# A change to a kernel

A Trainium2 kernel in Tile for eight cores. Each change is traced through the code before it is run; then its result is given, and at the end why.

## The reference

~~~python
import jax, jax.numpy as jnp
from jax import lax
import numpy as np
D_MODEL = 1024
BATCH = 1
SEQ = 1024
DEPTH = 1
N_META = 16
GLA_HEADS = 4
GLA_DK = D_MODEL // 2
GLA_DV = D_MODEL
GLA_DKH = GLA_DK // GLA_HEADS
GLA_DVH = GLA_DV // GLA_HEADS
GLA_RANK = 16
GATE_TAU = 16.0
CHUNK = 64
META_PAD = CHUNK - N_META
CONF_CH = D_MODEL
CONF_K = 31
D_FF = 2816
FFN_K = 3
IN_WIDTHS = (GLA_DK, GLA_DK, GLA_DV, GLA_DV, GLA_RANK, 2 * CONF_CH, D_MODEL, D_MODEL)
N_IN = sum(IN_WIDTHS)
RMS_EPS = 1e-6
LN_EPS = 1e-5
kernel_name = "gla_conformer_gated_hybrid_block"
def split_points(widths):
    pts, acc = [], 0
    for w in widths[:-1]:
        acc += w
        pts.append(acc)
    return pts
def rms_norm(x, g):
    xf = x.astype(jnp.float32)
    y = xf * lax.rsqrt(jnp.mean(xf * xf, axis=-1, keepdims=True) + RMS_EPS)
    return (y * g.astype(jnp.float32)).astype(x.dtype)
def layer_norm(x, g, b):
    xf = x.astype(jnp.float32)
    mu = jnp.mean(xf, axis=-1, keepdims=True)
    var = jnp.mean(jnp.square(xf - mu), axis=-1, keepdims=True)
    y = (xf - mu) * lax.rsqrt(var + LN_EPS)
    return (y * g.astype(jnp.float32) + b.astype(jnp.float32)).astype(x.dtype)
def causal_dwconv(x, w, b):
    K, C = w.shape
    out = lax.conv_general_dilated(
        x, w[:, None, :].astype(x.dtype), window_strides=(1,), padding=[(K - 1, 0)],
        dimension_numbers=("NWC", "WIO", "NWC"), feature_group_count=C)
    return out + b.astype(x.dtype)
def gla_chunked(q, k, v, log_a):
    out_dtype = v.dtype
    q, k, v, log_a = (t.astype(jnp.float32) for t in (q, k, v, log_a))
    B, H, T, dk = q.shape
    dv = v.shape[-1]
    n = T // CHUNK
    def to_chunks(t):
        return jnp.moveaxis(t.reshape(B, H, n, CHUNK, t.shape[-1]), 2, 0)
    qc, kc, vc, ac = (to_chunks(t) for t in (q, k, v, log_a))
    mask = jnp.tril(jnp.ones((CHUNK, CHUNK), dtype=bool))[:, :, None]
    def step(S, inp):
        qi, ki, vi, ai = inp
        b = jnp.cumsum(ai, axis=-2)
        b_last = b[..., -1:, :]
        o_inter = jnp.einsum('bhck,bhkv->bhcv', qi * jnp.exp(b), S)
        diff = b[..., :, None, :] - b[..., None, :, :]
        decay = jnp.where(mask, jnp.exp(jnp.where(mask, diff, 0.0)), 0.0)
        scores = jnp.einsum('bhik,bhjk,bhijk->bhij', qi, ki, decay)
        o = o_inter + jnp.einsum('bhij,bhjv->bhiv', scores, vi)
        S_new = S * jnp.exp(b_last)[..., 0, :, None] + jnp.einsum(
            'bhck,bhcv->bhkv', ki * jnp.exp(b_last - b), vi)
        return S_new, o
    S0 = jnp.zeros((B, H, dk, dv), jnp.float32)
    _, oc = lax.scan(step, S0, (qc, kc, vc, ac))
    return jnp.moveaxis(oc, 0, 2).reshape(B, H, T, dv).astype(out_dtype)
def setup_float32(seed: int = 0) -> dict:
    key = jax.random.key(0)
    ks = jax.random.split(key, 24)
    nrm = lambda k, shape, s: jax.random.normal(k, shape, jnp.float32) * s
    return {
        "x": nrm(ks[0], (BATCH, SEQ, D_MODEL), 1.0),
        "meta_tokens": nrm(ks[1], (N_META, D_MODEL), 1.0),
        "norm_mix_g": 1.0 + nrm(ks[2], (DEPTH, D_MODEL), 0.02),
        "w_in": nrm(ks[3], (DEPTH, D_MODEL, N_IN), D_MODEL ** -0.5),
        "w_alpha_up": nrm(ks[4], (DEPTH, GLA_RANK, GLA_DK), GLA_RANK ** -0.5),
        "b_alpha": nrm(ks[5], (DEPTH, GLA_DK), 0.1),
        "gla_norm_g": 1.0 + nrm(ks[6], (DEPTH, GLA_DV), 0.02),
        "w_gla_o": nrm(ks[7], (DEPTH, GLA_DV, D_MODEL), GLA_DV ** -0.5),
        "conf_dw_w": nrm(ks[8], (DEPTH, CONF_K, CONF_CH), CONF_K ** -0.5),
        "conf_dw_b": nrm(ks[9], (DEPTH, CONF_CH), 0.02),
        "conf_ln_g": 1.0 + nrm(ks[10], (DEPTH, CONF_CH), 0.02),
        "conf_ln_b": nrm(ks[11], (DEPTH, CONF_CH), 0.02),
        "w_conf_o": nrm(ks[12], (DEPTH, CONF_CH, D_MODEL), CONF_CH ** -0.5),
        "w_out": nrm(ks[13], (DEPTH, D_MODEL, D_MODEL), D_MODEL ** -0.5),
        "norm_ffn_g": 1.0 + nrm(ks[14], (DEPTH, D_MODEL), 0.02),
        "w_up": nrm(ks[15], (DEPTH, D_MODEL, 2 * D_FF), D_MODEL ** -0.5),
        "ffn_dw_w": nrm(ks[16], (DEPTH, FFN_K, D_FF), FFN_K ** -0.5),
        "ffn_dw_b": nrm(ks[17], (DEPTH, D_FF), 0.02),
        "w_down": nrm(ks[18], (DEPTH, D_FF, D_MODEL), D_FF ** -0.5),
        "final_norm_g": 1.0 + nrm(ks[19], (D_MODEL,), 0.02),
    }
def reference_float32(x, meta_tokens, norm_mix_g, w_in, w_alpha_up, b_alpha, gla_norm_g, w_gla_o,
              conf_dw_w, conf_dw_b, conf_ln_g, conf_ln_b, w_conf_o, w_out, norm_ffn_g,
              w_up, ffn_dw_w, ffn_dw_b, w_down, final_norm_g):
    B, S, D = x.shape
    L = S + N_META
    meta = jnp.broadcast_to(meta_tokens[None].astype(x.dtype), (B, N_META, D))
    h = jnp.concatenate([meta, x], axis=1)
    pts = split_points(IN_WIDTHS)
    seq_pad = [(0, 0), (0, 0), (META_PAD, 0), (0, 0)]
    def heads(t):
        return t.reshape(B, L, GLA_HEADS, -1).transpose(0, 2, 1, 3)
    for l in range(DEPTH):
        u = rms_norm(h, norm_mix_g[l])
        proj = u @ w_in[l]
        q, k, v, r, a_lr, c_in, g_gla, g_conf = jnp.split(proj, pts, axis=-1)
        log_a = jax.nn.log_sigmoid(
            (a_lr @ w_alpha_up[l] + b_alpha[l]).astype(jnp.float32)) / GATE_TAU
        qh = jnp.pad(heads(q) * (GLA_DKH ** -0.5), seq_pad)
        kh = jnp.pad(heads(k), seq_pad)
        vh = jnp.pad(heads(v), seq_pad)
        ah = jnp.pad(heads(log_a), seq_pad)
        o = gla_chunked(qh, kh, vh, ah)[:, :, META_PAD:]
        o = rms_norm(o.transpose(0, 2, 1, 3), gla_norm_g[l].reshape(GLA_HEADS, GLA_DVH))
        o = o.reshape(B, L, GLA_DV) * jax.nn.silu(r)
        br_gla = o @ w_gla_o[l]
        c1, c2 = jnp.split(c_in, 2, axis=-1)
        c = c1 * jax.nn.sigmoid(c2)
        c = causal_dwconv(c, conf_dw_w[l], conf_dw_b[l])
        c = layer_norm(c, conf_ln_g[l], conf_ln_b[l])
        br_conf = jax.nn.silu(c) @ w_conf_o[l]
        merged = jax.nn.sigmoid(g_gla) * br_gla + jax.nn.sigmoid(g_conf) * br_conf
        h = h + merged @ w_out[l]
        u = rms_norm(h, norm_ffn_g[l])
        a, bv = jnp.split(u @ w_up[l], 2, axis=-1)
        a = causal_dwconv(a, ffn_dw_w[l], ffn_dw_b[l])
        h = h + (jax.nn.silu(a) * bv) @ w_down[l]
    h = rms_norm(h, final_norm_g)
    return h[:, N_META:]
_drawn_inputs = setup_float32
def setup_float32(seed=0):
    import zlib
    import numpy as np
    out = dict(_drawn_inputs(seed))
    spreads = {}
    factors = {'norm_mix_g': 3.497,
     'b_alpha': 3.729,
     'gla_norm_g': 8.0,
     'conf_dw_b': 19.407,
     'conf_ln_g': 59.064,
     'conf_ln_b': 64.0,
     'norm_ffn_g': 12.124,
     'ffn_dw_b': 16.78,
     'final_norm_g': 8.046}
    for name, (base, spread) in spreads.items():
        noise = np.random.default_rng([zlib.crc32(name.encode()), seed]).standard_normal(out[name].shape)
        drawn = base * np.exp(spread * noise) if base else spread * noise
        out[name] = __import__('jax').numpy.asarray(drawn.astype(out[name].dtype))
    for name, factor in factors.items():
        out[name] = (out[name] * factor).astype(out[name].dtype)
    return out
def setup_inputs():
    return {k: jnp.asarray(v).astype(jnp.bfloat16) for k, v in setup_float32(0).items()}
def reference(**inputs):
    out = reference_float32(**{k: v.astype(jnp.float32) for k, v in inputs.items()})
    return jax.tree.map(lambda v: v.astype(jnp.bfloat16), out)
~~~

## The kernel

This version passes the check below.

~~~python
import contextlib
import concourse.bass as bass
from concourse import mybir
BF = mybir.dt.bfloat16
F32 = mybir.dt.float32
AF = mybir.ActivationFunctionType
OP = mybir.AluOpType
PSUM = bass.MemoryType.PSUM
def input_shard_spec():
    return {
        "w_alpha_up": (None, None, ("core_a", "core_b")),
        "b_alpha": (None, ("core_a", "core_b")),
        "conf_dw_w": (None, None, ("core_a", "core_b", "hbm")),
        "conf_dw_b": (None, ("core_a", "core_b", "hbm")),
    }
def kernel(tc, ins, outs):
    nc = tc.nc
    out = outs[0]
    groups = [list(range(8))]
    x = ins["x"][0]
    w_in = ins["w_in"][0]
    KT = 8
    L = 1040
    NT = 130
    HT = 65
    pid = nc.sync.partition_id()
    hd = nc.sync.snap(pid >> 1)
    def after(a, b, sync=False, why="order"):
        kind = mybir.DependencyClass.Sync if sync else mybir.DependencyClass.NoSync
        tc.add_manual_dep(a.ins, b.ins.name, mybir.DependencyInfo(kind, mybir.DependencyReason.DATA), reason=why)
    with contextlib.ExitStack() as es:
        const = es.enter_context(tc.tile_pool(name="const", bufs=1))
        work = es.enter_context(tc.tile_pool(name="work", bufs=2))
        wpool = es.enter_context(tc.tile_pool(name="wp", bufs=7))
        pmm = es.enter_context(tc.tile_pool(name="pmm", bufs=4, space=PSUM))
        ptp = es.enter_context(tc.tile_pool(name="ptp", bufs=2, space=PSUM))
        pacc = es.enter_context(tc.tile_pool(name="pacc", bufs=2, space=PSUM))
        dram = es.enter_context(tc.tile_pool(name="dram", bufs=1, space=bass.MemoryType.DRAM))
        def ps_mm(shape, name="mm"):
            return pmm.tile(shape, F32, tag="mm", name=name)
        xo = const.tile([128, 1024], BF, name="xo", tag="xo")
        nc.sync.dma_start(out=xo[:], in_=x[bass.ds(pid * 128, 128), :])
        meta_sb = const.tile([16, 1024], BF, name="meta_sb", tag="mx")
        vec0 = const.tile([8, 128], BF, name="vec0")
        wtp = const.tile([128, 8, KT, 128], BF, name="wtp", tag="wtp")
        wdma_tp = []
        held = []
        def tp_w(j, col):
            wdma_tp.append(nc.sync.dma_start(out=wtp[:, j], in_=w_in[:, bass.ds(col, 128)].rearrange("(k p) c -> p k c", p=128)))
            return wtp[:, j]
        nc.scalar.dma_start(out=vec0[:], in_=ins["norm_mix_g"][0].rearrange("(m p) -> m p", p=128))
        nc.scalar.dma_start(out=meta_sb[:], in_=ins["meta_tokens"][:, :])
        wa = const.tile([128, KT, 32], BF, name="wa")
        nc.vector.memset(wa[:], 0.0)
        nc.sync.dma_start(out=wa[:, :, 0:16], in_=w_in[:, 3072:3088].rearrange("(k p) c -> p k c", p=128))
        wk = tp_w(0, hd * 128 + 512)
        wq = tp_w(1, hd * 128)
        wup = const.tile([128, 128], BF, name="wup")
        nc.vector.memset(wup[:], 0.0)
        for g in range(4):
            nc.sync.dma_start(out=wup[32 * g:32 * g + 16, :], in_=ins["w_alpha_up"][0])
        vec2 = const.tile([2, 128], BF, name="vec2")
        nc.sync.dma_start(out=vec2[0:1, :], in_=ins["b_alpha"][:, :])
        nc.sync.dma_start(out=vec2[1:2, :], in_=ins["conf_dw_b"][:, :])
        wv = tp_w(2, pid * 128 + 1024)
        held.append(wdma_tp[-1])
        wc2 = tp_w(3, pid * 128 + 3088 + 1024)
        wc1 = tp_w(4, pid * 128 + 3088)
        cwj = const.tile([36, 4, 128], BF, name="cwj")
        nc.vector.memset(cwj[:], 0.0)
        for s in range(4):
            nc.sync.dma_start(out=cwj[5 - s:36 - s, s, :], in_=ins["conf_dw_w"][0])
        vecs = const.tile([128, 128], BF, name="vecs")
        nc.vector.memset(vecs[:], 0.0)
        r0 = 0
        for nm, rows in (("gla_norm_g", 8), ("conf_ln_g", 8), ("conf_ln_b", 8),
                         ("norm_ffn_g", 8), ("ffn_dw_w", 66), ("ffn_dw_b", 22)):
            src = ins[nm]
            if nm == "ffn_dw_w":
                src = src[0].rearrange("k (m p) -> (k m) p", p=128)
            else:
                src = src[0].rearrange("(m p) -> m p", p=128)
            nc.sync.dma_start(out=vecs[r0:r0 + rows, :], in_=src)
            r0 += rows
        hal = dram.tile([16, 1024], BF, name="hal")
        nc.sync.dma_start(out=hal[0:2, :], in_=ins["meta_tokens"][14:16, :])
        nc.sync.dma_start(out=hal[2:16, :].rearrange("(j t) d -> j t d", t=2),
                            in_=x[0:896, :].rearrange("(j q) d -> j q d", q=128)[:, 126:128, :])
        wr = tp_w(6, pid * 128 + 2048)
        wgc = tp_w(5, pid * 128 + 6160)
        wgg = tp_w(7, pid * 128 + 5136)
        ident = const.tile([128, 128], BF, name="ident")
        nc.gpsimd.memset(ident[:], 1.0)
        nc.gpsimd.affine_select(out=ident[:], in_=ident[:], compare_op=OP.is_equal, fill=0.0, base=0,
                                pattern=[[-1, 128]], channel_multiplier=1)
        mhalf = const.tile([128, 8], F32, name="mhalf")
        nc.gpsimd.memset(mhalf[:], -0.5)
        eps6 = const.tile([128, 1], F32, name="eps6")
        nc.gpsimd.memset(eps6[:], 1e-6)
        one1 = const.tile([128, 1], F32, name="one1")
        nc.gpsimd.memset(one1[:], 1.0)
        tri = const.tile([128, 128], BF, name="tri")
        nc.gpsimd.memset(tri[:], 1.0)
        nc.gpsimd.affine_select(out=tri[:], in_=tri[:], compare_op=OP.is_ge, fill=0.0, base=0,
                                pattern=[[1, 128]], channel_multiplier=-1)
        nc.gpsimd.memset(tri[0:64, 64:128], 0.0)
        resm = const.tile([128, L], BF, name="resm")
        nc.vector.memset(resm[:], 1.0)
        nc.vector.memset(resm[:, 0:1], 0.0)
        nc.vector.memset(resm[:, 16::64], 0.0)
        ones = const.tile([128, 128], BF, name="ones")
        nc.vector.memset(ones[:], 1.0)
        pre6 = nc.scalar.preload_act_table_set("natural_log_exp_and_others")
        wz = const.tile([128, 512], BF, name="wz", tag="aS")
        nc.vector.memset(wz[:], 0.0)
        wzp = ps_mm([128, 512], name="wzp")
        for i in range(9):
            nc.tensor.matmul(wzp[:], lhsT=wz[:, 0:128], rhs=wz[:], start=True, stop=True)
        pv0 = ptp.tile([128, 8], BF, tag="tp", name="pv0")
        nc.tensor.transpose(pv0[:], vec0[:], ident[0:8, 0:8])
        gmix = const.tile([128, 8], F32, name="gmix")
        nc.vector.tensor_copy(gmix[:], pv0[:])
        usend = [const.tile([128, 512], BF, name=f"us{h}") for h in range(2)]
        uX = [const.tile([128, 8, 512], BF, name=f"uX{h}", tag=f"uX{h}") for h in range(2)]
        uM = const.tile([128, KT, 16], BF, name="uM")
        def xtile(src, n, dst):
            ss = work.tile([128, 1], F32, name="ss", bufs=3)
            junk = work.tile([128, 1024], BF, name="junk", bufs=1)
            after(nc.scalar.activation(junk[0:n, :], src, AF.Square, accum_out=ss[0:n, :]), pre6)
            rs = work.tile([128, 1], F32, name="rs", bufs=3)
            after(nc.scalar.activation(rs[0:n, :], ss[0:n, :], AF.Ln, scale=1.0 / 1024, bias=eps6[0:n, :]), pre6)
            after(nc.scalar.activation(rs[0:n, :], rs[0:n, :], AF.Exp, scale=-0.5), pre6)
            xd = work.tile([128, 128], BF, name="xd", bufs=3)
            nc.vector.tensor_scalar(out=xd[0:n, 0:n], in0=ident[0:n, 0:n], scalar1=rs[0:n, :], scalar2=None, op0=OP.mult)
            for h in range(2):
                pt = (ptp, pacc)[h].tile([128, 4, 128], F32, tag=("tp", "acc")[h], name="pt")
                for k in range(4):
                    nc.tensor.matmul(pt[:, k, 0:n], lhsT=src[:, 512 * h + 128 * k:512 * h + 128 * k + 128], rhs=xd[0:n, 0:n],
                                     start=True, stop=True)
                if h == 0 or n == 16:
                    last = nc.vector.tensor_tensor(out=dst[h], in0=pt[:, :, 0:n],
                                                   in1=gmix[:, 4 * h:4 * h + 4].unsqueeze(2).to_broadcast([128, 4, n]), op=OP.mult)
                else:
                    for k in range(4):
                        last = nc.scalar.mul(dst[h][:, k, :], pt[:, k, 0:n], gmix[:, 4 + k:5 + k])
            return last
        def gather(dst, src, name):
            with tc.collective(replica_groups=groups, shared_outs=[dst[:]], sems=1, stream=name) as cc:
                (rsem,) = cc.sems
                inc = cc.remote_dma_broadcast_einops(dst[:], src[:], remote_sem=rsem, repeat="R p f -> S p R f")
                cc.wait_inc(rsem, inc, acquire=[dst[:]])
        def ux(k, r0, r1):
            return uX[k // 4][:, r0:r1, 128 * (k % 4):128 * (k % 4) + 128]
        PIECES = [(0, 400), (400, 384), (784, 256)]
        CH = [(0, 7), (7, 13), (13, 17)]
        kS = const.tile([128, L], BF, name="kS")
        qS = const.tile([128, L], BF, name="qS")
        aS = const.tile([128, L], BF, name="aS", tag="aS")
        gS = const.tile([128, L], F32, name="gS")
        bS = const.tile([128, L], F32, name="bS")
        Eq = const.tile([128, L], BF, name="Eq")
        Ek = const.tile([128, L], BF, name="Ek")
        bm = const.tile([128, 17], F32, name="bm")
        bl = const.tile([128, 17], F32, name="bl")
        T16 = 1.0 / 16.0
        BLK = [(0, 3), (3, 6), (6, 8)]
        def proj(w, pi, m0=0, p=None, hs=(0, 1)):
            if p is None:
                p = ps_mm([128, 512])
            o = 16 - m0 if pi == 0 else 0
            r0, r1 = BLK[pi]
            if pi == 0 and 0 in hs:
                for k in range(KT):
                    nc.tensor.matmul(p[:, 0:o], lhsT=w[:, k, :], rhs=uM[:, k, m0:16], start=(k == 0), stop=(k == KT - 1))
            for h in hs:
                for k in range(4 * h, 4 * h + 4):
                    nc.tensor.matmul(p[:, o:o + 128 * (r1 - r0)], lhsT=w[:, k, :], rhs=ux(k, r0, r1), start=(k == 0), stop=(k == KT - 1))
            return p
        exps = []
        def alpha(pi):
            c0, n = PIECES[pi]
            p = pacc.tile([128, 512], F32, tag="acc", name="pal")
            r0, r1 = BLK[pi]
            o = 16 if pi == 0 else 0
            for lo in ((0, 1) if pi == 0 else (1,)):
                for r in range(2):
                    for g in range(4):
                        k = 4 * r + g
                        nc.tensor.matmul(p[32 * g:32 * g + 32, o:n] if lo else p[32 * g:32 * g + 32, 0:16], lhsT=wa[:, k, :],
                                         rhs=ux(k, r0, r1) if lo else uM[:, k, :], start=(r == 0), stop=(r == 1))
            nc.scalar.copy(aS[:, c0:c0 + n], p[:, 0:n])
        def decay(pi):
            c0, n = PIECES[pi]
            pz = ptp.tile([128, 512], F32, tag="tp", name="pz")
            nc.tensor.matmul(pz[:, 0:n], lhsT=wup[:], rhs=aS[:, c0:c0 + n], start=True, stop=True)
            nc.vector.tensor_scalar(out=gS[:, c0:c0 + n], in0=pz[:, 0:n], scalar1=balpha, scalar2=0.0, op0=OP.add, op1=OP.min)
            ab = work.tile([128, 400], F32, name="ab")
            nc.scalar.activation(ab[:, 0:n], pz[:, 0:n], AF.Abs, bias=balpha)
            after(nc.scalar.activation(ab[:, 0:n], ab[:, 0:n], AF.Exp, scale=-1.0), pre6)
            nc.scalar.activation(ab[:, 0:n], ab[:, 0:n], AF.Ln, bias=one1[:])
            nc.vector.tensor_sub(gS[:, c0:c0 + n], gS[:, c0:c0 + n], ab[:, 0:n])
            nc.vector.tensor_tensor_scan(out=bS[:, c0:c0 + n], data0=resm[:, c0:c0 + n], data1=gS[:, c0:c0 + n], initial=0.0,
                                         op0=OP.mult, op1=OP.add)
            ca, cb = CH[pi]
            e0 = c0
            if pi == 0:
                nc.gpsimd.tensor_copy(bm[:, 0:1], bS[:, 7:8])
                nc.gpsimd.tensor_copy(bl[:, 0:1], bS[:, 15:16])
                ca, e0 = 1, 16
            nch = cb - ca
            nc.gpsimd.tensor_copy(bm[:, ca:cb], bS[:, e0 + 31:e0 + 64 * nch:64])
            nc.gpsimd.tensor_copy(bl[:, ca:cb], bS[:, e0 + 63:e0 + 64 * nch:64])
            eS = gS
            if pi == 0:
                nc.vector.tensor_scalar(out=eS[:, 0:16], in0=bS[:, 0:16], scalar1=bS[:, 7:8], scalar2=None, op0=OP.subtract)
            nc.vector.tensor_tensor(out=eS[:, e0:c0 + n].rearrange("p (c t) -> p c t", t=64),
                                    in0=bS[:, e0:c0 + n].rearrange("p (c t) -> p c t", t=64),
                                    in1=bS[:, e0 + 31:e0 + 64 * nch:64].unsqueeze(2).to_broadcast([128, nch, 64]), op=OP.subtract)
            nc.vector.tensor_scalar(out=eS[:, c0:c0 + n], in0=eS[:, c0:c0 + n], scalar1=640.0, scalar2=-640.0, op0=OP.min, op1=OP.max)
            exps.append(nc.scalar.activation(Eq[:, c0:c0 + n], eS[:, c0:c0 + n], AF.Exp, scale=T16))
            exps.append(nc.scalar.activation(Ek[:, c0:c0 + n], eS[:, c0:c0 + n], AF.Exp, scale=-T16))
        def keys(pi, p=None, hs=(0, 1)):
            c0, n = PIECES[pi]
            p = proj(wk, pi, p=p, hs=hs)
            if 1 in hs:
                nc.scalar.copy(kS[:, c0:c0 + n], p[:, 0:n])
            return p
        def queries(pi, p=None, hs=(0, 1)):
            c0, n = PIECES[pi]
            p = proj(wq, pi, p=p, hs=hs)
            if 1 in hs:
                nc.scalar.mul(qS[:, c0:c0 + n], p[:, 0:n], 128 ** -0.5)
            return p
        def weigh(t_, e_, pi):
            c0, n = PIECES[pi]
            nc.vector.tensor_mul(t_[:, c0:c0 + n], t_[:, c0:c0 + n], e_[:, c0:c0 + n])
        v_sb = const.tile([128, 9, 128], BF, name="v_sb")
        def values(a, b):
            p = ps_mm([128, 4, 128])
            for i in range(a, b):
                n = 16 if i == 0 else 128
                for k in range(KT):
                    nc.tensor.matmul(p[0:n, i - a, :], lhsT=uM[:, k, :] if i == 0 else ux(k, i - 1, i)[:, 0, :], rhs=wv[:, k, :],
                                     start=(k == 0), stop=(k == KT - 1))
            nn = 16 if a == 0 else 128
            nc.scalar.copy(v_sb[0:nn, a:b, :], p[0:nn, 0:b - a, :])
        hT = const.tile([128, KT, NT], BF, name="hT")
        sched = es.enter_context(contextlib.ExitStack())
        sched.enter_context(tc.manual_schedule(engines={mybir.EngineType.PE}))
        ulast = xtile(xo[:], 128, [u[:].rearrange("p (k t) -> p k t", k=4) for u in usend])
        for d in held:
            after(d, ulast, sync=True, why="the exchange goes first")
        gather(uX[0], usend[0], "u0")
        gather(uX[1], usend[1], "u1")
        xtile(meta_sb[:], 16, [uM[:, 4 * h:4 * h + 4, :] for h in range(2)])
        pt = ptp.tile([128, 8, 128], BF, tag="tp", name="pt")
        for k in range(KT):
            nc.tensor.transpose(pt[:, k, :], xo[:, 128 * k:128 * k + 128], ident[:])
        nc.vector.tensor_copy(hT[:, :, 2:NT], pt[:])
        for i in range(6):
            nc.tensor.matmul(wzp[:], lhsT=wz[:, 0:128], rhs=wz[:], start=True, stop=True)
        pv2 = ptp.tile([128, 2], BF, tag="tp", name="pv2")
        nc.tensor.transpose(pv2[:], vec2[:], ident[0:2, 0:2])
        v2T = const.tile([128, 2], F32, name="v2T")
        nc.vector.tensor_copy(v2T[:], pv2[:])
        balpha = v2T[:, 0:1]
        cbias = v2T[:, 1:2]
        pk0 = keys(0, None, (0,))
        pk1 = keys(1, None, (0,))
        pq0 = queries(0, None, (0,))
        alpha(0)
        alpha(1)
        keys(0, pk0, (1,))
        decay(0)
        weigh(kS, Ek, 0)
        keys(1, pk1, (1,))
        decay(1)
        weigh(kS, Ek, 1)
        queries(0, pq0, (1,))
        weigh(qS, Eq, 0)
        alpha(2)
        queries(1)
        weigh(qS, Eq, 1)
        decay(2)
        keys(2)
        weigh(kS, Ek, 2)
        queries(2)
        weigh(qS, Eq, 2)
        values(0, 1)
        values(1, 5)
        values(5, 9)
        fs = const.tile([128, 17], F32, name="fs")
        nc.gpsimd.tensor_sub(fs[:], bl[:], bm[:])
        nc.gpsimd.tensor_add(fs[:, 0:16], fs[:, 0:16], bm[:, 1:17])
        exps.append(nc.scalar.activation(fs[:, 0:16], fs[:, 0:16], AF.Exp, scale=T16))
        pre18 = nc.scalar.preload_act_table_set("silu_and_others")
        for e in exps:
            after(pre18, e)
        def act18(*a, **kw):
            i = nc.scalar.activation(*a, **kw)
            after(i, pre18)
            return i
        m32 = const.tile([128, 32], BF, name="m32")
        nc.vector.tensor_add(m32[:], ident[:, 0:32], ident[:, 32:64])
        nc.vector.tensor_add(m32[:], m32[:], ident[:, 64:96])
        nc.vector.tensor_add(m32[:], m32[:], ident[:, 96:128])
        nc.vector.tensor_scalar(out=m32[:], in0=m32[:], scalar1=0.5, scalar2=None, op0=OP.mult)
        cwg = const.tile([36, 4, 4, 32], BF, name="cwg")
        nc.gpsimd.tensor_copy(cwg[:], cwj[:].rearrange("q s (g c) -> q g s c", g=4))
        pw = ptp.tile([128, 4, 36], BF, tag="tp", name="pw")
        for g in range(4):
            nc.tensor.transpose(pw[:, g, :], cwg[:, g, :, :].rearrange("q s c -> q (s c)"), ident[0:36, 0:36])
        wsc = const.tile([128, 4, 36], BF, name="wsc")
        nc.vector.tensor_copy(wsc[:], pw[:])
        Wd = const.tile([128, 4, 36, 32], BF, name="Wd", tag="Wd")
        for g in range(4):
            nc.gpsimd.tensor_tensor(out=Wd[:, g], in0=wsc[:, g, :].unsqueeze(2).to_broadcast([128, 36, 32]),
                                    in1=m32[:].unsqueeze(1).to_broadcast([128, 36, 32]), op=OP.mult)
        def cols(i):
            return (0, 16) if i == 0 else (16 + 128 * (i - 1), 128)
        kT = const.tile([128, 9, 128], BF, name="kT")
        scT = const.tile([128, 9, 128], BF, name="scT")
        def scores(a, b):
            nn = 16 if a == 0 else 128
            p = ptp.tile([128, 4, 128], BF, tag="tp", name="kTp")
            for i in range(a, b):
                c0, n = cols(i)
                nc.tensor.transpose(p[0:n, i - a, :], kS[:, c0:c0 + n], ident[:])
            nc.vector.tensor_copy(kT[0:nn, a:b, :], p[0:nn, 0:b - a, :])
            p = ps_mm([128, 4, 128])
            for i in range(a, b):
                c0, n = cols(i)
                nc.tensor.matmul(p[0:n, i - a, 0:n], lhsT=kS[:, c0:c0 + n], rhs=qS[:, c0:c0 + n], start=True, stop=True)
            nc.vector.tensor_tensor(out=scT[0:nn, a:b, 0:nn], in0=p[0:nn, 0:b - a, 0:nn],
                                    in1=tri[0:nn, 0:nn].unsqueeze(1).to_broadcast([nn, b - a, nn]), op=OP.mult)
        th = const.tile([128, 4, 260], BF, name="th", tag="th")
        Y = const.tile([128, 4, 268], BF, name="Y")
        nc.vector.memset(Y[:, :, 0:8], 0.0)
        def proj4(w, g):
            p = ps_mm([128, 512])
            for k in range(KT):
                for s in range(4):
                    nc.tensor.matmul(p[32 * s:32 * s + 32, 0:4], lhsT=w[:, k, 32 * g:32 * g + 32], rhs=uM[:, k, s:16:4],
                                     start=(k == 0), stop=(k == KT - 1))
            for k in range(KT):
                for s in range(4):
                    nc.tensor.matmul(p[32 * s:32 * s + 32, 4:260], lhsT=w[:, k, 32 * g:32 * g + 32], rhs=ux(k, 0, 8)[:, :, s:128:4],
                                     start=(k == 0), stop=(k == KT - 1))
            return p
        def gated(g):
            p2 = proj4(wc2, g)
            act18(th[:, g, :], p2[:, 0:260], AF.Tanh, scale=0.5)
            p1 = proj4(wc1, g)
            nc.vector.scalar_tensor_tensor(out=Y[:, g, 8:268], in0=th[:, g, :], scalar=1.0, in1=p1[:, 0:260], op0=OP.add, op1=OP.mult)
        Sp = const.tile([128, 17, 128], BF, name="Sp")
        Wst = [None]
        def state0():
            p0 = ps_mm([128, 128], name="kv0")
            nc.tensor.matmul(p0[:], lhsT=kT[0:16, 0, :], rhs=v_sb[0:16, 0, :], start=True, stop=True)
            Wst[0] = work.tile([128, 128], F32, name="W", bufs=3)
            nc.vector.tensor_copy(Wst[0][:], p0[:])
        def states(grp):
            kv = []
            for half in (0, 1):
                p = pacc.tile([128, 4, 128], F32, tag="acc", name="kv")
                for j in range(4):
                    i = 1 + 4 * grp + j
                    if 2 * i - 1 + half < 16:
                        nc.tensor.matmul(p[:, j, :], lhsT=kT[64 * half:64 * half + 64, i, :],
                                         rhs=v_sb[64 * half:64 * half + 64, i, :], start=True, stop=True)
                kv.append(p)
            for j in range(4):
                for half in (0, 1):
                    W = Wst[0]
                    c = 2 * (1 + 4 * grp + j) - 1 + half
                    nc.scalar.activation(Sp[:, c, :], W[:], AF.Copy, scale=fs[:, c - 1:c])
                    if c < 16:
                        W2 = work.tile([128, 128], F32, name="W", bufs=3)
                        nc.vector.scalar_tensor_tensor(out=W2[:], in0=W[:], scalar=fs[:, c - 1:c], in1=kv[half][:, j, :],
                                                       op0=OP.mult, op1=OP.add)
                        Wst[0] = W2
        gated(0)
        gated(1)
        scores(0, 1)
        scores(1, 4)
        scores(4, 7)
        gated(2)
        scores(7, 9)
        state0()
        states(0)
        gated(3)
        states(1)
        pv = ptp.tile([128, 128], BF, tag="tp", name="pv")
        nc.tensor.transpose(pv[:], vecs[:], ident[:])
        vT = const.tile([128, 128], F32, name="vT")
        nc.vector.tensor_copy(vT[:], pv[:])
        ggla = vT[:, 0:8]
        lng = vT[:, 8:16]
        lnb = vT[:, 16:24]
        gffn = vT[:, 24:32]
        fw = vT[:, 32:98].rearrange("p (k m) -> p k m", k=3)
        fb = vT[:, 98:120]
        snd = [const.tile([128, 8, w * NT], BF, name=f"snd{i}") for i, w in enumerate((1, 2, 2))]
        rcv = [const.tile([128, 8, w * NT], BF, name=f"rcv{i}") for i, w in enumerate((1, 2, 2))]
        def a2a(rcv, snd, name):
            with tc.collective(replica_groups=groups, shared_outs=[rcv[:]], sems=1, stream=name) as cc:
                (rsem,) = cc.sems
                inc = cc.remote_dma_broadcast_einops(rcv[:], snd[:], remote_sem=rsem, rearrange="R p S f -> S p R f")
                cc.wait_inc(rsem, inc, acquire=[rcv[:]])
        def gate_proj(w, dst, o, func, scale, pieces=(0, 1, 2)):
            for pi in pieces:
                n = (386, 384, 256)[pi]
                p = proj(w, pi, 14)
                a, b = ((0, 3), (3, 6), (6, 8))[pi]
                lo = 0
                if pi == 0:
                    act18(dst[:, 0, o:o + 2], p[:, 0:2], func, scale=scale)
                    lo = 2
                act18(dst[:, a:b, o + 2:o + NT], p[:, lo:n].rearrange("p (s t) -> p s t", t=128), func, scale=scale)
            if 2 in pieces:
                nc.vector.tensor_copy(dst[:, 1:8, o:o + 2], dst[:, 0:7, o + 128:o + 130])
        for rhos in ((0, 1), (2,), (3,)):
            p = ps_mm([128, 512])
            lo = 4 if rhos[0] < 2 else 3
            for i, rho in enumerate(rhos):
                for d in range(9):
                    for g in range(4):
                        nc.tensor.matmul(p[32 * g:32 * g + 32, 256 * i:256 * i + 260 - lo], lhsT=Wd[:, g, 4 * d + 3 - rho, :],
                                         rhs=Y[:, g, lo + d:260 + d], start=(d == 0), stop=(d == 8))
            for i, rho in enumerate(rhos):
                o = 256 * i
                if lo == 3:
                    nc.scalar.activation(snd[0][:, 0, rho - 2:rho - 1], p[:, 0:1], AF.Identity, bias=cbias)
                    o = 1
                nc.scalar.activation(snd[0][:, :, 2 + rho:NT:4], p[:, o:o + 256].rearrange("p (s t) -> p s t", t=32),
                                     AF.Identity, bias=cbias)
        nc.vector.tensor_copy(snd[0][:, 1:8, 0:2], snd[0][:, 0:7, 128:130])
        a2a(rcv[0], snd[0], "x0")
        gate_proj(wr, snd[1], NT, AF.Silu, 1.0)
        for (a, b) in ((0, 1), (1, 5), (5, 9)):
            p = ps_mm([128, 4, 128])
            for i in range(a, b):
                c0, n = cols(i)
                nc.tensor.matmul(p[:, i - a, 0:n], lhsT=v_sb[0:n, i, :], rhs=scT[0:n, i, 0:n], start=(i == a), stop=(i == 0),
                                 skip_group_check=True)
                if i > 0:
                    for half in (0, 1):
                        c = 1 + 2 * (i - 1) + half
                        nc.tensor.matmul(p[:, i - a, 64 * half:64 * half + 64], lhsT=Sp[:, c, :],
                                         rhs=qS[:, c0 + 64 * half:c0 + 64 * half + 64], start=False, stop=(i == b - 1 and half == 1),
                                         skip_group_check=True)
            if a == 0:
                nc.vector.tensor_copy(snd[1][:, 0, 0:2], p[:, 0, 14:16])
            else:
                nc.vector.tensor_copy(snd[1][:, a - 1:b - 1, 2:NT], p[:])
        nc.vector.tensor_copy(snd[1][:, 1:8, 0:2], snd[1][:, 0:7, 128:130])
        a2a(rcv[1], snd[1], "x1")
        def rstd_sum(sq, groups_of_k, dim, eps):
            G = len(groups_of_k)
            p = ptp.tile([HT, 2, G], F32, tag="tp", name="psum_sq")
            for h, ks in enumerate(groups_of_k):
                for j in range(2):
                    for n_, k in enumerate(ks):
                        nc.tensor.matmul(p[:, j, h:h + 1], lhsT=sq[:, k, HT * j:HT * j + HT], rhs=ones[:, 0:1],
                                         start=(n_ == 0), stop=(n_ == len(ks) - 1))
            st = work.tile([HT, 2, G], F32, name="st")
            nc.vector.tensor_scalar(out=st[:], in0=p[:], scalar1=1.0 / dim, scalar2=eps, op0=OP.mult, op1=OP.add)
            nc.gpsimd.tensor_tensor(out=st[:], in0=st[:], in1=mhalf[0:HT, 0:2 * G].rearrange("p (j h) -> p j h", j=2), op=OP.pow)
            dg = work.tile([HT, G, 2, HT], BF, name="dg")
            for h in range(G):
                nc.vector.tensor_tensor(out=dg[:, h], in0=ident[0:HT, 0:HT].unsqueeze(1).to_broadcast([HT, 2, HT]),
                                        in1=st[:, :, h:h + 1].to_broadcast([HT, 2, HT]), op=OP.mult)
            return dg
        def rstd_bcast(dg, G, dst):
            for h0 in range(0, G, 2):
                w_ = min(2, G - h0)
                pb = ptp.tile([128, 512], F32, tag="tp", name="pbc")
                for i in range(w_):
                    nc.tensor.matmul(pb[:, NT * i:NT * i + NT], lhsT=ones[0:HT, :], rhs=dg[:, h0 + i].rearrange("p j t -> p (j t)"),
                                     start=True, stop=True)
                nc.vector.tensor_copy(dst[:, h0:h0 + w_, :], pb[:, 0:w_ * NT].rearrange("p (h t) -> p h t", h=w_))
        gate_proj(wgc, snd[2], 0, AF.Tanh, 0.5, (0,))
        crv = rcv[0][:]
        p = ps_mm([128, NT])
        for k in range(KT):
            nc.tensor.matmul(p[:], lhsT=ones[:], rhs=crv[:, k, :], start=(k == 0), stop=(k == KT - 1))
        mu = work.tile([128, NT], F32, name="mu")
        nc.vector.tensor_scalar(out=mu[:], in0=p[:], scalar1=1.0 / 1024, scalar2=None, op0=OP.mult)
        cc_ = const.tile([128, KT, NT], BF, name="cc_", tag="Ek")
        nc.vector.tensor_tensor(out=cc_[:], in0=crv, in1=mu[:].unsqueeze(1).to_broadcast([128, KT, NT]), op=OP.subtract)
        sq2 = work.tile([128, KT, NT], BF, name="sq")
        nc.vector.tensor_mul(sq2[:], cc_[:], cc_[:])
        rln = work.tile([128, 1, NT], BF, name="rln")
        gate_proj(wgc, snd[2], 0, AF.Tanh, 0.5, (1, 2))
        dln = rstd_sum(sq2, [range(8)], 1024.0, 1e-5)
        gate_proj(wgg, snd[2], NT, AF.Tanh, 0.5, (0,))
        rstd_bcast(dln, 1, rln)
        sc_ = const.tile([128, KT, NT], BF, name="sc_", tag="th")
        for q4 in range(2):
            s4 = slice(4 * q4, 4 * q4 + 4)
            nc.vector.tensor_tensor(out=cc_[:, s4, :], in0=cc_[:, s4, :], in1=rln[:].to_broadcast([128, 4, NT]), op=OP.mult)
            for k in range(4 * q4, 4 * q4 + 4):
                act18(sc_[:, k, :], cc_[:, k, :], AF.Silu, scale=lng[:, k:k + 1], bias=lnb[:, k:k + 1])
        gate_proj(wgg, snd[2], NT, AF.Tanh, 0.5, (1,))
        rrv = rcv[1][:, :, NT:2 * NT]
        rg = const.tile([128, KT, NT], BF, name="rg", tag="Eq")
        nc.vector.tensor_tensor(out=rg[:], in0=rrv, in1=ggla.unsqueeze(2).to_broadcast([128, KT, NT]), op=OP.mult)
        orv = rcv[1][:, :, 0:NT]
        sq = work.tile([128, KT, NT], BF, name="sq")
        nc.vector.tensor_mul(sq[:], orv, orv)
        z = const.tile([128, KT, NT], BF, name="z", tag="kS")
        nc.vector.tensor_mul(z[:], orv, rg[:])
        dgl = rstd_sum(sq, [(2 * h, 2 * h + 1) for h in range(4)], 256.0, 1e-6)
        gate_proj(wgg, snd[2], NT, AF.Tanh, 0.5, (2,))
        a2a(rcv[2], snd[2], "x2")
        wdma = []
        def wload(dst, src, kt, n):
            i = nc.sync.dma_start(out=dst.rearrange("p (k c) -> p k c", k=kt), in_=src.rearrange("(k p) c -> p k c", p=128))
            if len(wdma) >= 2:
                after(i, wdma[-2], sync=True, why="pace")
            wdma.append(i)
        def mat1024(src, name, tile=None):
            parts = []
            for h in range(2):
                t = tile[:, 4096 * h:4096 * h + 4096] if tile is not None else wpool.tile([128, 4096], BF, tag="w", name=f"{name}{h}")[:]
                wload(t, src[:, 512 * h:512 * h + 512], 8, 512)
                parts.append(t.rearrange("p (k c) -> p k c", k=8))
            return lambda m, k: parts[m // 4][:, k, 128 * (m % 4):128 * (m % 4) + 128]
        xh = const.tile([2, 1024], BF, name="xh", tag="mx")
        nc.sync.dma_start(out=xh[:], in_=hal[bass.ds(pid * 2, 2), :])
        gfin = const.tile([128, 1024], BF, name="gfin", tag="xo")
        nc.sync.dma_start(out=gfin[:], in_=ins["final_norm_g"].rearrange("(o d) -> o d", o=1).to_broadcast([128, 1024]))
        wco = mat1024(ins["w_conf_o"][0], "wco")
        wo_t = const.tile([128, 8192], BF, name="wo_t", tag="big")
        wo = mat1024(ins["w_gla_o"][0], "wo", wo_t)
        wout = mat1024(ins["w_out"][0], "wout")
        wu = ins["w_up"][0]
        wups = []
        pair = None
        for j in range(11):
            if j in (3, 4):
                t = const.tile([128, 4096], BF, name=f"wu{j}", tag=f"uX{j - 3}")[:]
            elif j in (5, 6):
                if j == 5:
                    pair = const.tile([128, 8192], BF, name=f"wu{j}", tag="wtp")
                t = pair[:, 4096 * ((j - 1) % 2):4096 * ((j - 1) % 2) + 4096]
            else:
                t = wpool.tile([128, 4096], BF, tag="w", name=f"wu{j}")[:]
            wload(t[:, 0:2048], wu[:, 256 * j:256 * j + 256], 8, 256)
            wload(t[:, 2048:4096], wu[:, 2816 + 256 * j:2816 + 256 * j + 256], 8, 256)
            wups.append(t.rearrange("p (h k c) -> p h k c", h=2, k=8))
        wd = ins["w_down"][0]
        wds = []
        for j in range(6):
            kts = 4 if j < 5 else 2
            t = wpool.tile([128, 4096], BF, tag="w", name=f"wd{j}")[:]
            wload(t[:, 0:1024 * kts], wd[512 * j:512 * j + 128 * kts, :], kts, 1024)
            wds.append(t.rearrange("p (k c) -> p k c", k=4))
        pt2 = ptp.tile([128, 8, 2], BF, tag="tp", name="pt2")
        for k in range(KT):
            nc.tensor.transpose(pt2[:, k, :], xh[:, 128 * k:128 * k + 128], ident[0:2, 0:2])
        nc.vector.tensor_copy(hT[:, :, 0:2], pt2[:])
        MG = ((0, 3), (3, 6), (6, 8))
        def big(w, rhs, evac, mg_=MG):
            for (a, b) in mg_:
                p = ps_mm([128, 3, NT])
                for m in range(a, b):
                    for k in range(KT):
                        nc.tensor.matmul(p[:, m - a, :], lhsT=w(m, k), rhs=rhs[:, k, :], start=(k == 0), stop=(k == KT - 1))
                evac(a, b, p[:, 0:b - a, :])
        tcf = rcv[2][:, :, 0:NT]
        tg = rcv[2][:, :, NT:2 * NT]
        mg = const.tile([128, KT, NT], BF, name="mg", tag="aS")
        def ev_conf(a, b, p):
            nc.vector.scalar_tensor_tensor(out=mg[:, a:b, :], in0=tcf[:, a:b, :], scalar=1.0, in1=p, op0=OP.add, op1=OP.mult)
        big(wco, sc_, ev_conf, MG[:1])
        rog = const.tile([128, 4, NT], BF, name="rog")
        rstd_bcast(dgl, 4, rog)
        nc.vector.tensor_tensor(out=z[:].rearrange("p (h s) t -> p h s t", s=2), in0=z[:].rearrange("p (h s) t -> p h s t", s=2),
                                in1=rog[:].unsqueeze(2).to_broadcast([128, 4, 2, NT]), op=OP.mult)
        big(wco, sc_, ev_conf, MG[1:])
        def ev_gla(a, b, p):
            t = work.tile([128, 3, NT], BF, name="cft")
            nc.vector.scalar_tensor_tensor(out=t[:, 0:b - a, :], in0=tg[:, a:b, :], scalar=1.0, in1=p, op0=OP.add, op1=OP.mult)
            nc.vector.tensor_add(mg[:, a:b, :], mg[:, a:b, :], t[:, 0:b - a, :])
        big(wo, z, ev_gla)
        h1 = const.tile([128, KT, NT], BF, name="h1", tag="qS")
        sq3 = work.tile([128, KT, NT], BF, name="sq")
        hg = const.tile([128, KT, NT], BF, name="hg", tag="Eq")
        def ev_out(a, b, p):
            nc.vector.scalar_tensor_tensor(out=h1[:, a:b, :], in0=p, scalar=0.5, in1=hT[:, a:b, :], op0=OP.mult, op1=OP.add)
            nc.vector.tensor_tensor(out=hg[:, a:b, :], in0=h1[:, a:b, :], in1=gffn[:, a:b].unsqueeze(2).to_broadcast([128, b - a, NT]),
                                    op=OP.mult)
            nc.scalar.activation(sq3[:, a:b, :], h1[:, a:b, :], AF.Square)
        big(wout, mg, ev_out)
        NPRE = 3
        rff = work.tile([128, 1, NT], BF, name="rln")
        u2 = const.tile([128, KT, NT], BF, name="u2", tag="resm")
        def up(m, rhs):
            w = wups[m // 2]
            mm = m % 2
            p = ps_mm([128, 2, NT])
            for h in range(2):
                for k in range(KT):
                    nc.tensor.matmul(p[:, h, :], lhsT=w[:, h, k, 128 * mm:128 * mm + 128], rhs=rhs[:, k, :],
                                     start=(k == 0), stop=(k == KT - 1))
            return p
        pre = [up(0, hg)]
        dff = rstd_sum(sq3, [range(8)], 1024.0, 1e-6)
        pre.append(up(1, hg))
        pre.append(up(2, hg))
        rstd_bcast(dff, 1, rff)
        nc.vector.tensor_tensor(out=u2[:], in0=hg[:], in1=rff[:].to_broadcast([128, KT, NT]), op=OP.mult)
        act = const.tile([128, 22, 128], BF, name="act", tag="Wd")
        for m in range(22):
            if m < NPRE:
                p = work.tile([128, 2, NT], F32, name="pn")
                nc.vector.tensor_tensor(out=p[:], in0=pre[m][:], in1=rff[:].to_broadcast([128, 2, NT]), op=OP.mult)
            else:
                p = up(m, u2)
            t = work.tile([128, 128], F32, name="fft", bufs=3)
            nc.scalar.activation(t[:], p[:, 0, 2:130], AF.Identity, scale=fw[:, 2, m:m + 1], bias=fb[:, m:m + 1])
            nc.vector.scalar_tensor_tensor(out=t[:], in0=p[:, 0, 1:129], scalar=fw[:, 1, m:m + 1], in1=t[:], op0=OP.mult, op1=OP.add)
            nc.vector.scalar_tensor_tensor(out=t[:], in0=p[:, 0, 0:128], scalar=fw[:, 0, m:m + 1], in1=t[:], op0=OP.mult, op1=OP.add)
            sl = work.tile([128, 128], BF, name="ffs", bufs=3)
            act18(sl[:], t[:], AF.Silu)
            nc.vector.tensor_mul(act[:, m, :], sl[:], p[:, 1, 2:130])
        sel = const.tile([128, 64], BF, name="sel")
        nc.gpsimd.tensor_add(sel[:], ident[:, 0:64], ident[:, 64:128])
        fin = const.tile([128, 1024], BF, name="fin", tag="kT")
        every = const.tile([128, 8, 1024], BF, name="every", tag="big")
        oview = out[0].rearrange("(r t p) d -> t p r d", t=2, p=64)
        FSL = [slice(0, 64), slice(64, 128)]
        def down(half):
            pool, tag = ((pacc, "acc"), (pmm, "mm"))[half]
            po = [pool.tile([128, 512], F32, tag=tag, name=f"po{h}") for h in range(2)]
            for i in range(11):
                for h in range(2):
                    for par in range(2):
                        m = 2 * i + par
                        w = wds[m // 4]
                        nc.tensor.matmul(po[h][FSL[par], :], lhsT=act[:, m, 64 * half:64 * half + 64],
                                         rhs=w[:, m % 4, 512 * h:512 * h + 512], start=(i == 0), stop=(i == 10),
                                         skip_group_check=True)
            return po
        def merge(half, po):
            s = FSL[half]
            ps = []
            for h in range(2):
                pb = work.tile([128, 512], BF, name="pb", bufs=2)
                (nc.scalar.copy if h == 0 else nc.vector.tensor_copy)(pb[:], po[h][:])
                p = ptp.tile([128, 512], F32, tag="tp", name="pf")
                for k in range(4):
                    nc.tensor.matmul(p[s, 128 * k:128 * k + 128], lhsT=h1[:, 4 * h + k, 2 + 64 * half:66 + 64 * half], rhs=ident[:],
                                     start=(k == 0), stop=False, skip_group_check=True)
                nc.tensor.matmul(p[s, :], lhsT=sel[:], rhs=pb[:], start=False, stop=True, skip_group_check=True)
                ps.append(p)
            return ps
        def finish(half, ps):
            s = FSL[half]
            sf = work.tile([128, 2], F32, name="sf")
            junk = work.tile([128, 1024], BF, name="junk", bufs=1)
            nc.scalar.activation(junk[s, 0:512], ps[0][s, :], AF.Square, accum_out=sf[s, 0:1])
            nc.scalar.activation(junk[s, 512:1024], ps[1][s, :], AF.Square, accum_out=sf[s, 1:2])
            sf1 = work.tile([128, 1], F32, name="sf1")
            nc.vector.tensor_add(sf1[s, :], sf[s, 0:1], sf[s, 1:2])
            nc.vector.tensor_scalar(out=sf1[s, :], in0=sf1[s, :], scalar1=1.0 / 1024, scalar2=1e-6, op0=OP.mult, op1=OP.add)
            rf = work.tile([128, 1], F32, name="rf")
            nc.gpsimd.tensor_tensor(out=rf[s, :], in0=sf1[s, :], in1=mhalf[s, 0:1], op=OP.pow)
            for h in range(2):
                nc.vector.scalar_tensor_tensor(out=fin[s, 512 * h:512 * h + 512], in0=ps[h][s, :], scalar=rf[s, :],
                                               in1=gfin[s, 512 * h:512 * h + 512], op0=OP.mult, op1=OP.mult)
            with tc.collective(replica_groups=groups, shared_outs=[every[s]], sems=1, stream=f"out{half}") as cc:
                (rsem,) = cc.sems
                inc = cc.remote_dma_broadcast_einops(every[s], fin[s, :], remote_sem=rsem, repeat="R p f -> S p R f")
                cc.wait_inc(rsem, inc, acquire=[every[s]])
            nc.sync.dma_start(out=oview[half], in_=every[s])
        poA = down(0)
        psA = merge(0, poA)
        poB = down(1)
        finish(0, psA)
        finish(1, merge(1, poB))
~~~

## The check

Each version is built for the chip and then run in the instruction-level simulator with its race detector on. The run must end, and the outputs must be finite and agree with the reference within bounds. A version can fail by a data race, a semaphore race, a deadlock, NaN or inf, wrong values, a read of memory that it has not written, or a refusal by the build. The simulator fills memory that was never written with NaN and refuses most reads of bytes that still belong to an earlier tile. Tile gives a tile its slot at its first write; tiles of one tag take their slots in the order in which the code first writes them, while other ready work may be reordered; a deadlock over slots is found when the kernel is built.

## Change 1, to the kernel above

~~~diff
--- before.py
+++ after.py
@@ -157,7 +157,7 @@
         qS = const.tile([128, L], BF, name="qS")
         aS = const.tile([128, L], BF, name="aS", tag="aS")
         gS = const.tile([128, L], F32, name="gS")
-        bS = const.tile([128, L], F32, name="bS")
+        bS = const.tile([128, L], F32, name="bS", tag="bS")
         Eq = const.tile([128, L], BF, name="Eq")
         Ek = const.tile([128, L], BF, name="Ek")
         bm = const.tile([128, 17], F32, name="bm")
@@ -281,8 +281,8 @@
         alpha(2)
         queries(1)
         weigh(qS, Eq, 1)
+        keys(2)
         decay(2)
-        keys(2)
         weigh(kS, Ek, 2)
         queries(2)
         weigh(qS, Eq, 2)
@@ -333,25 +333,20 @@
                 nc.tensor.matmul(p[0:n, i - a, 0:n], lhsT=kS[:, c0:c0 + n], rhs=qS[:, c0:c0 + n], start=True, stop=True)
             nc.vector.tensor_tensor(out=scT[0:nn, a:b, 0:nn], in0=p[0:nn, 0:b - a, 0:nn],
                                     in1=tri[0:nn, 0:nn].unsqueeze(1).to_broadcast([nn, b - a, nn]), op=OP.mult)
-        th = const.tile([128, 4, 260], BF, name="th", tag="th")
+        G = const.tile([128, L], BF, name="G", tag="th")
         Y = const.tile([128, 4, 268], BF, name="Y")
         nc.vector.memset(Y[:, :, 0:8], 0.0)
-        def proj4(w, g):
-            p = ps_mm([128, 512])
-            for k in range(KT):
+        def gated(pi):
+            c0, n = PIECES[pi]
+            th = work.tile([128, 400], BF, name="thp")
+            p2 = proj(wc2, pi)
+            act18(th[:, 0:n], p2[:, 0:n], AF.Tanh, scale=0.5)
+            p1 = proj(wc1, pi)
+            nc.vector.scalar_tensor_tensor(out=G[:, c0:c0 + n], in0=th[:, 0:n], scalar=1.0, in1=p1[:, 0:n], op0=OP.add, op1=OP.mult)
+        def phases(c0, c1):
+            for g in range(4):
                 for s in range(4):
-                    nc.tensor.matmul(p[32 * s:32 * s + 32, 0:4], lhsT=w[:, k, 32 * g:32 * g + 32], rhs=uM[:, k, s:16:4],
-                                     start=(k == 0), stop=(k == KT - 1))
-            for k in range(KT):
-                for s in range(4):
-                    nc.tensor.matmul(p[32 * s:32 * s + 32, 4:260], lhsT=w[:, k, 32 * g:32 * g + 32], rhs=ux(k, 0, 8)[:, :, s:128:4],
-                                     start=(k == 0), stop=(k == KT - 1))
-            return p
-        def gated(g):
-            p2 = proj4(wc2, g)
-            act18(th[:, g, :], p2[:, 0:260], AF.Tanh, scale=0.5)
-            p1 = proj4(wc1, g)
-            nc.vector.scalar_tensor_tensor(out=Y[:, g, 8:268], in0=th[:, g, :], scalar=1.0, in1=p1[:, 0:260], op0=OP.add, op1=OP.mult)
+                    nc.vector.tensor_copy(Y[32 * s:32 * s + 32, g, 8 + c0 // 4:8 + c1 // 4], G[32 * g:32 * g + 32, c0 + s:c1:4])
         Sp = const.tile([128, 17, 128], BF, name="Sp")
         Wst = [None]
         def state0():
@@ -380,15 +375,16 @@
                                                        op0=OP.mult, op1=OP.add)
                         Wst[0] = W2
         gated(0)
-        gated(1)
         scores(0, 1)
         scores(1, 4)
+        gated(1)
+        phases(0, 784)
         scores(4, 7)
         gated(2)
-        scores(7, 9)
+        phases(784, 1040)
         state0()
         states(0)
-        gated(3)
+        scores(7, 9)
         states(1)
         pv = ptp.tile([128, 128], BF, tag="tp", name="pv")
         nc.tensor.transpose(pv[:], vecs[:], ident[:])
@@ -564,9 +560,11 @@
         def big(w, rhs, evac, mg_=MG):
             for (a, b) in mg_:
                 p = ps_mm([128, 3, NT])
-                for m in range(a, b):
-                    for k in range(KT):
-                        nc.tensor.matmul(p[:, m - a, :], lhsT=w(m, k), rhs=rhs[:, k, :], start=(k == 0), stop=(k == KT - 1))
+                for ks in ((range(6), range(6, KT)) if a == 0 else (range(KT),)):
+                    for m in range(a, b):
+                        for k in ks:
+                            nc.tensor.matmul(p[:, m - a, :], lhsT=w(m, k), rhs=rhs[:, k, :], start=(k == 0), stop=(k == KT - 1),
+                                             skip_group_check=True)
                 evac(a, b, p[:, 0:b - a, :])
         tcf = rcv[2][:, :, 0:NT]
         tg = rcv[2][:, :, NT:2 * NT]
@@ -593,29 +591,35 @@
                                     op=OP.mult)
             nc.scalar.activation(sq3[:, a:b, :], h1[:, a:b, :], AF.Square)
         big(wout, mg, ev_out)
-        NPRE = 3
+        NPRE = 4
         rff = work.tile([128, 1, NT], BF, name="rln")
         u2 = const.tile([128, KT, NT], BF, name="u2", tag="resm")
         def up(m, rhs):
             w = wups[m // 2]
             mm = m % 2
             p = ps_mm([128, 2, NT])
-            for h in range(2):
-                for k in range(KT):
-                    nc.tensor.matmul(p[:, h, :], lhsT=w[:, h, k, 128 * mm:128 * mm + 128], rhs=rhs[:, k, :],
-                                     start=(k == 0), stop=(k == KT - 1))
+            for ks in ((range(6), range(6, KT)) if m == 0 else (range(KT),)):
+                for h in range(2):
+                    for k in ks:
+                        nc.tensor.matmul(p[:, h, :], lhsT=w[:, h, k, 128 * mm:128 * mm + 128], rhs=rhs[:, k, :],
+                                         start=(k == 0), stop=(k == KT - 1), skip_group_check=True)
             return p
-        pre = [up(0, hg)]
+        raw = const.tile([128, NPRE, 2, NT], BF, name="raw", tag="bS")
+        def up_pre(m):
+            p = up(m, hg)
+            nc.scalar.copy(raw[:, m], p[:])
+            return raw[:, m]
+        pre = [up_pre(0)]
         dff = rstd_sum(sq3, [range(8)], 1024.0, 1e-6)
-        pre.append(up(1, hg))
-        pre.append(up(2, hg))
+        for m in range(1, NPRE):
+            pre.append(up_pre(m))
         rstd_bcast(dff, 1, rff)
         nc.vector.tensor_tensor(out=u2[:], in0=hg[:], in1=rff[:].to_broadcast([128, KT, NT]), op=OP.mult)
         act = const.tile([128, 22, 128], BF, name="act", tag="Wd")
         for m in range(22):
             if m < NPRE:
-                p = work.tile([128, 2, NT], F32, name="pn")
-                nc.vector.tensor_tensor(out=p[:], in0=pre[m][:], in1=rff[:].to_broadcast([128, 2, NT]), op=OP.mult)
+                p = work.tile([128, 2, NT], BF, name="pn")
+                nc.vector.tensor_tensor(out=p[:], in0=pre[m], in1=rff[:].to_broadcast([128, 2, NT]), op=OP.mult)
             else:
                 p = up(m, u2)
             t = work.tile([128, 128], F32, name="fft", bufs=3)
~~~

### Trace

1. Hunks in order.
- `keys(2)` moves ahead of `decay(2)`: tag "mm" against tag "tp".
- `th` is replaced by `G` [128, 1040] BF in tag "th". `proj4` goes; `gated(pi)` now uses `proj` and a `thp` work tile; `phases` copies `G` into `Y` across partitions.
- Call order: `gated(1)` moves after `scores(1, 4)`, `phases` is called twice, `scores(7, 9)` moves after `states(0)`, and `gated(3)` goes.
- `big`: for `a == 0` the k loop is split into 0..5 and 6..7 around the m loop, with `skip_group_check=True`.
- `NPRE` becomes 4. `up` splits k the same way for `m == 0`. `raw` (BF, tag "bS") receives a ScalarE copy of each early `up`. `pn` becomes BF.

2. Can `raw` take the slot of `bS` too early? `raw` is 4·2·130·2 = 2080 bytes and `bS` is 4160, so it fits. The readers of `bS` are all inside `decay(0..2)`: the `bm`/`bl` copies and the subtractions. `raw` is first written by `nc.scalar.copy(raw[:, m], p[:])`, much later, and the slot's release waits for those accessors. No conflict here.

3. Does `keys(2)` before `decay(2)` starve a PE wait? `alpha(2)` has filled `aS` from an "acc" tile. `keys(2)` needs one of four "mm" slots, freed by the ScalarE copy to `kS`. `decay(2)` takes a "tp" slot. `weigh(kS, Ek, 2)` still comes after both of its producers. The order is sound.

4. Does `phases` lay out `Y` as `proj4` did? Previously row 32s+c, group g, column 8+j held channel 32g+c at time 4j+s.
- `G` columns are times 0..1039: piece 0 has 16 meta columns plus 384, piece 1 covers 400..783, piece 2 covers 784..1039.
- First call: `Y[..., 8:204]` is 196 wide and `G[..., s:784:4]` gives 196 elements.
- Second call: `Y[..., 204:268]` is 64 wide and `G[..., 784+s:1040:4]` gives 64.
- Middle trip g=1, s=2: `Y[64:96, 1, ...]` takes `G[32:64, 2::4]`, which is channel 32+c at time 4j+2. This matches.
Each copy is one SBUF input on VectorE with 32 partitions at a quadrant start. The conv reads up to column 260+8 = 268, all written, with 0:8 set by the memset.

5. Are all of `G`'s columns written before they are read? `phases(0, 784)` follows `gated(0)` and `gated(1)`; `phases(784, 1040)` follows `gated(2)`. `sc_` later takes tag "th" at 2080 bytes, the size of `G`, after `phases` has finished reading. `thp` adds 2·800 bytes while `pn` gives back 2·520, a small net growth.

6. Does the moved `scores(7, 9)` leave `states` reading unwritten `kT`? `states(0)` uses i = 1..4, covered by `scores(1, 4)` and `scores(4, 7)`. `states(1)` uses i = 5..8 and now follows `scores(7, 9)` directly. The attention output loop, the later reader of `scT`, also comes after. Closed by `i = 1 + 4 * grp + j`.

7. What does the split do inside one PSUM bank in `big`? `p = ps_mm([128, 3, NT])` is 3·130·4 = 1560 bytes, so the three m regions share one 2 KiB bank, and each matmul writes all 128 partitions. Run `big(wco, sc_, ev_conf, MG[:1])`, where a=0, b=3:
- m=0, k=0 has `start=True`: bits are cleared over the bank, columns 0..129 overwritten and marked. k=1..5 accumulate.
- m=1, k=0 has `start=True`. The Trainium skill's page "PSUM — Partial Sum Buffer" states that such a matmul clears the bits over the whole 2 KiB bank on every quadrant it writes, without clearing data. So the bits of columns 0..129 go clear. k=1..5 accumulate in 130..259.
- m=2, k=0 clears the bits of 0..259. k=1..5 accumulate in 260..389.
- Second pass: m=0, k=6 has `start=False` and finds clear bits, so it overwrites the sum of k=0..5; k=7 adds. m=1 goes the same way. m=2 finds its bits set and is correct.
Thus m=0 and m=1 end with only k=6 and k=7, two of eight contraction blocks.

8. Might `start` clear only the columns it names, so that the split is harmless? The unchanged attention loop argues against this: `start=(i == a)` is set once per bank and the first matmul of i = a+1 has `start=False`, which is right only if the first start cleared the bits of the other columns as well, the slot having been used before. `merge` uses the same idiom with `start=(k == 0)` over four column blocks. The interleaved starts of `alpha` and `down` lie in different quadrants or different banks, so they do not clear one another. The old `big` finished each m before the next start, so the clear harmed nothing. The whole-bank clear stands.

9. Would something refuse the open groups at build or run? `skip_group_check=True` is on these matmuls, and the same argument is used by passing loops with several open groups in one bank. The page reports that such a clobber raises no error and only shows as wrong numbers. The remaining sums are finite, since all operands were written.

10. Which results are hit? `big` with a=0 occurs for `wco`, `wo` and `wout`, so feature blocks 0 and 1 (256 of 1024) of `mg` and `h1` are wrong. `wout` then contracts over the wrong `mg` blocks, spreading the error to all features.

11. `up(0, hg)`: `p` is [128, 2, 130], 1040 bytes in one bank. h=0 runs k=0..5, then h=1, k=0 starts and clears h=0's bits; h=0, k=6 overwrites. The `a` half for m=0 keeps only k=6 and 7. This is the same fault.

12. Remaining `up_pre`: ScalarE reads PSUM and writes BF into SBUF, which is legal; `pn` in BF is read by ScalarE and VectorE at the same slices as before. m=3 uses `wups[1]`, already loaded. Copying out frees the "mm" slots, so four early trips do not hold them all. No deadlock follows from this.

13. Weighing: layout, slots and ordering of the conv rewrite and of `raw` hold. The split k loops lose partial sums on every schedule, because PE order is the written order, and first at `wco`. The riskiest other access, `raw` over `bS`, closes on the `decay` reads. The forecast is a finished run with finite outputs that lie far from the reference.

Verdict before the run: it gives wrong values (chance of passing: 3 in 100).

### Result

The version gave wrong values.

~~~text
AssertionError: relative error 7.951464e-01 > 2e-2
assert 0.7951463727945607 < 0.02
~~~

## Trying a fix

Steps 7 and 11 found the fault behind `relative error 7.951464e-01 > 2e-2`: later `start` flags clear the bank between the two k passes. The repair must start each bank once, on its first matmul, in both `big` and `up`, keeping the split.

~~~diff
--- before.py
+++ after.py
@@ -564,5 +564,5 @@
                     for m in range(a, b):
                         for k in ks:
-                            nc.tensor.matmul(p[:, m - a, :], lhsT=w(m, k), rhs=rhs[:, k, :], start=(k == 0), stop=(k == KT - 1),
+                            nc.tensor.matmul(p[:, m - a, :], lhsT=w(m, k), rhs=rhs[:, k, :], start=(k == 0 and m == a), stop=(k == KT - 1),
                                              skip_group_check=True)
                 evac(a, b, p[:, 0:b - a, :])
@@ -603,5 +603,5 @@
                     for k in ks:
                         nc.tensor.matmul(p[:, h, :], lhsT=w[:, h, k, 128 * mm:128 * mm + 128], rhs=rhs[:, k, :],
-                                         start=(k == 0), stop=(k == KT - 1), skip_group_check=True)
+                                         start=(k == 0 and h == 0), stop=(k == KT - 1), skip_group_check=True)
             return p
         raw = const.tile([128, NPRE, 2, NT], BF, name="raw", tag="bS")
~~~

The one start clears every bit of the bank. Each other column block then overwrites at k=0 and adds from k=1 to k=7, across both passes. The blocks are disjoint and PE order is fixed. Tiles and space do not change. The remaining risk is a hidden error in `phases` or the BF rounding of `raw`; the 196 and 64 column counts match, and the rounding is small against 2e-2. Chance of passing: 93 in 100.

The patched version passed the check.

The pass confirms the cause: one start per bank restores the sums of both passes in `big` and `up`. The patch cures the fault, though the patched version was not run on a chip. It keeps the split k loops and gives up no part of the change. The two matmul lines were patched together, so no run shows what either does alone.

## Why change 1 failed

A matmul with `start=True` clears the written-bits of its whole bank on the quadrants it writes, and a later matmul without it overwrites where the bit is clear. The rule is from the Trainium skill's page "PSUM — Partial Sum Buffer", measured on trn2, so a chip would also give wrong numbers, with no error. The earlier kernel had the same `start=(k == 0)`, but finished each group before the next start.

The trace in hindsight. The forecast was right, by the right cause. Step 7 decided it, and step 11 found the same fault in `up`; the patched version has neither. The result settles step 9's doubt: the build accepted the interleaved groups under `skip_group_check=True`, and only the comparison caught them. The patched version keeps `phases`, `raw` in tag "bS" and the moved calls, so its pass bears out the conclusions of steps 2 to 6 and 12 in the simulator.

To carry over. When a contraction loop is split so that several accumulation groups sharing a PSUM bank and quadrant are open at once, check that no matmul with `start=True` is issued there while a group that still has matmuls to come is unfinished, since it clears that group's bits. Where the groups use disjoint columns, one start on the first matmul issued there is enough.
